# A change to a kernel

A Trainium2 kernel in Tile for eight cores. Each change is traced through the code before it is run; then its result is given, and at the end why.

## The inputs

From the reference program:

~~~python
D_MODEL = 1024
BATCH = 1
SEQ = 2048
DEPTH = 1
CHUNK = 64
N_META = 16
HEAD_DIM = 64
A_HEADS = 8
A_KV_HEADS = 2
A_WINDOW = 128
A_WINDOW_CHUNKS = A_WINDOW // CHUNK
B_HEADS = 8
B_KV_RANK = 128
IDX_HEADS = 8
IDX_DIM = 64
TOPK_MAX = 256
B_Q_BLOCK = 64
D_FF = -(-8 * D_MODEL // (3 * 256)) * 256
DEEPNORM_ALPHA = (2 * DEPTH) ** 0.25
DEEPNORM_BETA = (8 * DEPTH) ** -0.25
A_Q = A_HEADS * HEAD_DIM
A_KV = A_KV_HEADS * HEAD_DIM
B_Q = B_HEADS * HEAD_DIM
IN_COLS = (A_Q, A_KV, A_KV, B_Q, B_KV_RANK, IDX_HEADS * IDX_DIM, IDX_DIM, IDX_HEADS, 2 * D_MODEL)
IN_WIDTH = sum(IN_COLS)
kernel_name = "hybrid_swa_sink_dsa_gated_deepnorm"
_drawn_inputs = setup_float32
def setup_float32(seed: int = 0) -> dict:
    key = jax.random.key(0)
    ks = jax.random.split(key, 24)
    def nrm(k, shape, scale):
        return jax.random.normal(k, shape, jnp.float32) * scale
    beta = DEEPNORM_BETA
    return {
        "x": nrm(ks[0], (BATCH, SEQ, D_MODEL), 1.0),
        "meta_tokens": nrm(ks[1], (N_META, D_MODEL), 1.0),
        "ln0_g": 1.0 + nrm(ks[2], (D_MODEL,), 0.02),
        "ln0_b": nrm(ks[3], (D_MODEL,), 0.02),
        "w_in": nrm(ks[4], (DEPTH, D_MODEL, IN_WIDTH), D_MODEL ** -0.5),
        "b_gate": nrm(ks[5], (DEPTH, 2 * D_MODEL), 0.02),
        "kv_norm_g": 1.0 + nrm(ks[6], (DEPTH, B_KV_RANK), 0.02),
        "w_uk": nrm(ks[7], (DEPTH, B_HEADS, B_KV_RANK, HEAD_DIM), B_KV_RANK ** -0.5),
        "w_uv": nrm(ks[8], (DEPTH, B_HEADS, B_KV_RANK, HEAD_DIM), B_KV_RANK ** -0.5),
        "k_idx_g": 1.0 + nrm(ks[9], (DEPTH, IDX_DIM), 0.02),
        "k_idx_b": nrm(ks[10], (DEPTH, IDX_DIM), 0.02),
        "sinks": nrm(ks[11], (DEPTH, A_HEADS), 0.5),
        "w_o_a": nrm(ks[12], (DEPTH, A_Q, D_MODEL), A_Q ** -0.5 * beta),
        "w_o_b": nrm(ks[13], (DEPTH, B_Q, D_MODEL), B_Q ** -0.5 * beta),
        "w_out": nrm(ks[14], (DEPTH, D_MODEL, D_MODEL), D_MODEL ** -0.5 * beta),
        "ln1_g": 1.0 + nrm(ks[15], (DEPTH, D_MODEL), 0.02),
        "ln1_b": nrm(ks[16], (DEPTH, D_MODEL), 0.02),
        "w_ff_gate": nrm(ks[17], (DEPTH, D_MODEL, D_FF), D_MODEL ** -0.5),
        "w_ff_up": nrm(ks[18], (DEPTH, D_MODEL, D_FF), D_MODEL ** -0.5),
        "w_ff_down": nrm(ks[19], (DEPTH, D_FF, D_MODEL), D_FF ** -0.5 * beta),
        "ln2_g": 1.0 + nrm(ks[20], (DEPTH, D_MODEL), 0.02),
        "ln2_b": nrm(ks[21], (DEPTH, D_MODEL), 0.02),
    }
def setup_float32(seed=0):
    import zlib
    import numpy as np
    out = dict(_drawn_inputs(seed))
    spreads = {}
    factors = {'meta_tokens': 8.0,
     'b_gate': 8.0,
     'kv_norm_g': 8.0,
     'k_idx_g': 5.134,
     'k_idx_b': 6.364,
     'sinks': 8.0,
     'ln1_g': 2.748,
     'ln1_b': 2.729,
     'ln2_g': 2.953,
     'ln2_b': 2.749}
    for name, (base, spread) in spreads.items():
        noise = np.random.default_rng([zlib.crc32(name.encode()), seed]).standard_normal(out[name].shape)
        drawn = base * np.exp(spread * noise) if base else spread * noise
        out[name] = __import__('jax').numpy.asarray(drawn.astype(out[name].dtype))
    for name, factor in factors.items():
        out[name] = (out[name] * factor).astype(out[name].dtype)
    return out
def setup_inputs():
    return {k: jnp.asarray(v).astype(jnp.bfloat16) for k, v in setup_float32(0).items()}
~~~

## The kernel

This version passes the check below. Parts that the changes do not touch are left out, as marked.

~~~python
from contextlib import ExitStack
import numpy as np
import concourse.bass as bass
import concourse.tile as tile
from concourse import mybir
from concourse.kernels.custom_comms.mesh import tile_mesh_allgather_device
BF = mybir.dt.bfloat16
F32 = mybir.dt.float32
ALU = mybir.AluOpType
AF = mybir.ActivationFunctionType
PSUM = bass.MemoryType.PSUM
GROUPS = [list(range(8))]
NIT = 10
NE = 2
TOPK = 256
NEG = -1.0e30
ALPHA = 2.0 ** 0.25
DFF = 2816
SLOPE = [2.0 ** -(h + 1) for h in range(8)]
def input_shard_spec():
    return {}
UNIT = 2.0 ** -100
C_ROW, C_KOWN, C_MASK, C_SWA, C_QSC, C_PW, C_I8, C_END = 0, 8, 264, 520, 936, 940, 956, 972
def _ncols(r, t):
    return (r if t == 0 else 15 - r) * 128 + 144
def _tables():
    tb = np.zeros((8, 128, C_END), np.float32)
    p = np.arange(128)
    for c in range(8):
        for t in range(2):
            b = c if t == 0 else 15 - c
            q = 16 + 128 * b + p
            future = (p[None, :] > p[:, None]) & (p[None, :] // 64 == p[:, None] // 64)
            hidden = p[None, :] // 64 > p[:, None] // 64
            kown = np.where(future, 2 * q[:, None] - q[None, :], q[None, :])
            tb[c, :, C_KOWN + 128 * t:C_KOWN + 128 * t + 128] = -kown * UNIT
            tb[c, :, C_MASK + 128 * t:C_MASK + 128 * t + 128] = np.where(hidden, NEG, -q[None, :] * UNIT)
            halo, meta = q[:64] - 64, np.arange(16)
            k = np.concatenate([q, halo, meta] if t == 0 else [q, meta, halo])
            d = -np.abs(q[:, None] - k[None, :]).astype(np.float32)
            d[:, :128][hidden] = NEG
            hc = slice(128, 192) if t == 0 else slice(144, 208)
            d[64:, hc] = NEG
            if b == 0:
                d[:, hc] = NEG
            tb[c, :, C_SWA + 208 * t:C_SWA + 208 * t + 208] = d
            n_all = _ncols(c, t)
            for half in range(2):
                n = n_all - (64 if half == 0 else 0)
                chi = np.sqrt(max(n_all / TOPK - 1.0, 0.0))
                clo = np.sqrt(max(n_all / max(n - TOPK + 1, 1) - 1.0, 0.0))
                r = slice(64 * half, 64 * half + 64)
                tb[c, r, C_ROW + t] = 0.5 * (chi + clo) * 1.01
                tb[c, r, C_ROW + 2 + t] = 0.5 * (chi - clo)
                tb[c, r, C_ROW + 4 + t] = NEG * 0.1 if n <= TOPK else -NEG
        for j in range(4):
            tb[c, :64, C_QSC + j] = 0.125 / SLOPE[2 * j]
            tb[c, 64:, C_QSC + j] = 0.125 / SLOPE[2 * j + 1]
        tb[c, :, C_PW:C_PW + 16] = 2.0 ** -np.arange(16, dtype=np.float32)
        tb[c, :, C_I8:C_I8 + 16] = np.arange(1, 17, dtype=np.float32)
    kpos = np.concatenate([16 + 128 * j + p for j in list(range(8)) + [15 - r for r in range(1, 8)]] + [np.arange(16)])
    return tb, kpos.astype(np.float64)
def _weave(*gens):
    live = [[g, n, 0] for g, n in gens]
    while live:
        live.sort(key=lambda e: e[2] / e[1])
        e = live[0]
        try:
            next(e[0])
            e[2] += 1
        except StopIteration:
            live.remove(e)
def _chain(*gens):
    for g in gens:
        yield from g
def kernel(tc: tile.TileContext, ins: dict, outs: list) -> None:
    nc = tc.nc
    V, S, G, PE, Y = nc.vector, nc.scalar, nc.gpsimd, nc.tensor, nc.sync
    out = outs[0]
    tb_np, kpos_np = _tables()
    tb_d = nc.inline_tensor(tb_np)
    kneg_d = nc.inline_tensor((kpos_np.reshape(1, -1) * -UNIT).astype(np.float32))
    id_d = nc.inline_tensor(np.eye(128, dtype=np.float32))
    E = mybir.EngineType
    pid = Y.partition_id()
# ... lines 86 to 90 left out
    with es:
        cp = es.enter_context(tc.tile_pool(name="const", bufs=1))
        wp = es.enter_context(tc.tile_pool(name="w8k", bufs=7))
        ps = es.enter_context(tc.tile_pool(name="psum", bufs=2, space=PSUM))
        e2pool = tc.tile_pool(name="early2", bufs=1, side="right")
        e2 = e2pool.__enter__()
        e1pool = tc.tile_pool(name="early1", bufs=1)
        e1 = e1pool.__enter__()
        def big():
            return ps.tile([128, 1024], F32, tag="big", bufs=2, name="big")
        def trb():
            return ps.tile([128, 1024], BF, tag="tr", bufs=2, name="trb")
        def trf():
            return ps.tile([128, 512], F32, tag="tr", bufs=2, name="trf")
        def acc():
            return ps.tile([128, 512], F32, tag="acc", bufs=2, name="acc")
        def accb():
            return ps.tile([128, 1024], BF, tag="acc", bufs=2, name="accb")
        def wload(src_ap, view):
            w = wp.tile([128, 4096], BF, tag="w", name="w")
            Y.dma_start(view(w), src_ap)
            return w
        def v8(w, kb=8):
            return w[:].rearrange("p (kb c) -> p kb c", kb=kb)
        xo = [e1.tile([128, 1024], BF, name=f"xo{t}") for t in range(2)]
        xh = e1.tile([128, 1024], BF, name="xh")
        xm = e1.tile([16, 1024], BF, name="xm")
        prm = e1.tile([18, 128], BF, name="prm")
        idf = cp.tile([128, 128], F32, name="idf")
        idb = cp.tile([128, 128], BF, name="idb")
        wlat = e1.tile([128, 8, 712], BF, name="wlat")
        tb = cp.tile([128, C_END], F32, name="tb")
        kneg = cp.tile([128, 1936], F32, name="kneg")
        kvg = cp.tile([128, 128], BF, name="kvg")
        wuk = e2.tile([128, 8, 64], BF, name="wuk")
        wuv = cp.tile([128, 8, 64], BF, name="wuv")
        bg = e2.tile([1, 2048], BF, name="bg")
        sinkb = e2.tile([128, 8], BF, name="sinkb")
        lng = e1.tile([128, 1024], BF, name="lng")
        lnb = e1.tile([128, 1024], BF, name="lnb")
        ln1g = cp.tile([128, 1024], BF, name="ln1g")
        ln1b = cp.tile([128, 1024], BF, name="ln1b")
# ... lines 133 to 149 left out
        halfc = cp.tile([128, 2], F32, name="halfc")
        V.memset(halfc[:, 0:1], -0.5)
        V.memset(halfc[:, 1:2], 0.5)
        ones1 = cp.tile([1, 128], BF, name="ones1")
        V.memset(ones1[:], 1.0)
        def rstd_of(dst, var_ap, eps):
            n = var_ap.shape[0]
            tmp = cp.tile([128, 1], F32, tag="rs", bufs=4, name="rs")
            V.tensor_scalar(tmp[:n, :], var_ap, eps, None, ALU.add)
            G.tensor_tensor(dst, tmp[:n, :], halfc[:n, 0:1], ALU.pow)
        def ln_stats(src, n, width):
            nch = max(width // 512, 1)
            st = cp.tile([128, nch, 6], F32, tag="bst", bufs=4, name="bst")
            w = width // nch
            for i in range(nch):
                V.bn_stats(st[:n, i, :], src[:n, i * w:(i + 1) * w])
            mv = cp.tile([128, 2], F32, tag="bmv", bufs=8, name="bmv")
            V.bn_aggr(mv[:n, :], st[:n, :, :].rearrange("p a b -> p (a b)"))
            return mv
        hTh = e2.tile([128, 8, 416], BF, name="hTh")
        hTl = e1.tile([128, 8, 272], BF, name="hTl")
        h_tok = [cp.tile([128, 1024], F32, name=f"xn{t}") for t in range(2)]
        gb = cp.tile([128, 18], F32, name="gb")
        gate_scr = cp.tile([1, 16], BF, name="gate_scr")
        def normalized(src, n, xn):
            mv = ln_stats(src, n, 1024)
            rs = cp.tile([128, 1], F32, tag="rsd", bufs=8, name="rsd")
            rstd_of(rs[:n, :], mv[:n, 1:2], 1e-5)
            nb = cp.tile([128, 1], F32, tag="nb", bufs=8, name="nb")
            V.scalar_tensor_tensor(nb[:n, :], mv[:n, 0:1], -1.0, rs[:n, :], ALU.mult, ALU.mult)
            S.activation(xn[:n, :], src[:n, :], AF.Identity, bias=nb[:n, :], scale=rs[:n, :])
        def ln0_own(t):
            pt = big()
            hf = e1.tile([128, 8, 128], F32, tag="hf", bufs=2, name="hf")
            for kb in range(8):
                PE.transpose(pt[:, kb * 128:(kb + 1) * 128], h_tok[t][:, kb * 128:(kb + 1) * 128], idf[:])
            for kb in range(8):
                S.activation(hf[:, kb, :], pt[:, kb * 128:(kb + 1) * 128], AF.Identity, bias=gb[:, 8 + kb:9 + kb], scale=gb[:, kb:kb + 1])
                if kb % 4 == 3:
                    k4 = slice(kb - 3, kb + 1)
                    hh = hTh[:, k4, t * 128:(t + 1) * 128]
                    V.tensor_copy(hh, hf[:, k4, :])
                    V.tensor_sub(hTl[:, k4, t * 128:(t + 1) * 128], hf[:, k4, :], hh)
        def ln0_rest():
            xnh = e1.tile([128, 1024], F32, tag="xnh", name="xnh")
# ... lines 195 to 202 left out
            xnm = e1.tile([16, 1024], F32, tag="xnm", name="xnm")
# ... lines 204 to 207 left out
            hm = e1.tile([128, 8, 16], F32, name="hm")
# ... lines 209 to 212 left out
        wsc = [cp.tile([128, 8], F32, name=f"wsc{t}") for t in range(2)]
        mine = [cp.tile([128, 4, 128], BF, name=f"mine{t}") for t in range(2)]
        mmeta = cp.tile([128, 3, 16], BF, name="mmeta")
        cmeta = cp.tile([16, 128], BF, name="cmeta")
        every = [cp.tile([128, 8, 4, 128], BF, name=f"every{t}") for t in range(2)]
        def latent(t):
# ... lines 219 to 227 left out
            rk = cp.tile([128, 1], F32, tag="rsd", bufs=8, name="rsd")
            rstd_of(rk[:n, :], mv[:n, 1:2], 1e-5)
            junk = e1.tile([128, 128], BF, tag="lj", bufs=2, name="lj")
            ss = cp.tile([128, 1], F32, tag="ss", bufs=4, name="ss")
            S.activation(junk[:n, :], pt[:n, 0:128], AF.Square, scale=128 ** -0.5, accum_out=ss[:n, :])
            rs = cp.tile([128, 1], F32, tag="rsd", bufs=8, name="rsd")
            rstd_of(rs[:n, :], ss[:n, :], 1e-6)
            kn = e1.tile([128, 2, 64], F32, tag="kn", bufs=2, name="kn")
            V.tensor_scalar(kn[:n, :, :], pt[:n, 128:192].unsqueeze(1).to_broadcast([n, 2, 64]), mv[:n, 0:1], rk[:n, :], ALU.subtract, ALU.mult)
            cdst = cmeta[:, :] if meta else mine[t][:, 3, :]
            V.scalar_tensor_tensor(cdst, pt[:n, 0:128], rs[:n, :], kvg[:n, :], ALU.mult, ALU.mult)
            if not meta:
                V.tensor_scalar(wsc[t][:], pt[:, 192:200], 8 ** -0.5 * 64 ** -0.5, None, ALU.mult)
            pk = trf()
            PE.transpose(pk[:, :n], kn[:n, :, :].rearrange("p a b -> p (a b)"), idf[:n, :n])
            dst = (lambda i: mmeta[:, i, :]) if meta else (lambda i: mine[t][:, i, :])
            kf = e1.tile([128, 128], F32, tag="kf", bufs=2, name="kf")
            V.tensor_scalar(kf[:, :n], pk[:, :n], gb[:, 16:17], gb[:, 17:18], ALU.mult, ALU.add)
            V.tensor_copy(dst(0), kf[:, :n])
            V.tensor_sub(dst(1), kf[:, :n], dst(0))
            pc = trb()
            PE.transpose(pc[:, :n], cdst, idb[:n, :n])
            S.copy(dst(2), pc[:, :n])
        qih = cp.tile([128, 4, 2, 128], BF, name="qih")
        qil = cp.tile([128, 4, 2, 128], BF, name="qil")
        def index_queries():
            pt = big()
            for m in range(4):
                o = pt[:, m * 256:(m + 1) * 256]
                for i in range(16):
                    hs = hTh if i < 8 else hTl
                    PE.matmul(o, wlat[:, i % 8, 128 + m * 128:256 + m * 128], hs[:, i % 8, 0:256], start=(i == 0), stop=(i == 15))
                if m % 2:
                    hf = slice(512 * (m // 2), 512 * (m // 2) + 512)
                    qd = qih[:, m - 1:m + 1, :, :].rearrange("p m t c -> p (m t c)")
                    S.copy(qd, pt[:, hf])
                    V.tensor_sub(qil[:, m - 1:m + 1, :, :].rearrange("p m t c -> p (m t c)"), pt[:, hf], qd)
        qlT = cp.tile([128, 8, 2, 128], BF, name="qlT")
        def latent_queries(tp):
            wukT = tp.tile([128, 4, 128], BF, tag="ob", name="wukT")
            qbT = tp.tile([128, 4, 2, 128], BF, tag="on", bufs=2, name="qbT")
            wqb = v8(wload(w_in[:, :, 768:1280], v8))
            pt = accb()
            for m in range(4):
                PE.transpose(pt[:, m * 128:(m + 1) * 128], wuk[:, 2 * m:2 * m + 2, :].rearrange("p h d -> p (h d)"), idb[:])
            V.tensor_copy(wukT[:].rearrange("p m r -> p (m r)"), pt[:, 0:512])
            yield
            for m in range(0, 4, 2):
                pt = acc()
                for i in range(2):
                    for kb in range(8):
                        PE.matmul(pt[:, 256 * i:256 * i + 256], wqb[:, kb, (m + i) * 128:(m + i) * 128 + 128], hTh[:, kb, 0:256], start=(kb == 0), stop=(kb == 7))
                S.copy(qbT[:, m:m + 2, :, :].rearrange("p m t c -> p (m t c)"), pt[:])
                yield
            for m0 in range(0, 4, 2):
                for i in range(2):
                    pq = acc()
                    r = slice(64 * i, 64 * i + 64)
                    for k in range(2):
                        PE.matmul(pq[:, 256 * k:256 * k + 256], wukT[r, m0 + k, :], qbT[r, m0 + k, :, :], start=True, stop=True)
                    for k in range(2):
                        h = 2 * (m0 + k) + i
                        S.activation(qlT[:, h, :, :].rearrange("p t c -> p (t c)"), pq[:, 256 * k:256 * k + 256], AF.Copy, scale=-0.125 * UNIT / SLOPE[h])
                    yield
        sinkf = e2.tile([128, 8], F32, name="sinkf")
        nsink = e2.tile([128, 8], F32, name="nsink")
        kaT = e2.tile([128, 400], BF, name="kaT")
        ksw = e2.tile([128, 400], BF, name="ksw")
        va = e2.tile([128, 2, 2, 128], BF, name="va")
        qaT = e2.tile([128, 4, 2, 128], BF, name="qaT")
        oaT = [cp.tile([128, 4, 128], BF, name=f"oaT{t}") for t in range(2)]
        gt = [cp.tile([128, 2048], BF, name=f"gt{t}") for t in range(2)]
        def window_proj():
            V.tensor_copy(sinkf[:], sinkb[:])
            V.tensor_scalar(nsink[:], sinkb[:], -1.0, None, ALU.mult)
            half_view = lambda w: w[:, 0:2048].rearrange("p (kb c) -> p kb c", kb=8)
            wkv = half_view(wload(w_in[:, :, 512:768], half_view))
            wqa = v8(wload(w_in[:, :, 0:512], v8))
            pt = acc()
            for kb in range(8):
                PE.matmul(pt[:, :400], wkv[:, kb, 0:128], hTh[:, kb, 0:400], start=(kb == 0), stop=(kb == 7))
            S.copy(kaT[:], pt[:, :400])
            for i in range(2):
                Y.dma_start(ksw[64 * i:64 * i + 64, :], kaT[64 - 64 * i:128 - 64 * i, :])
# ... lines 312 to 331 left out
        def gates():
            for cchunk in range(4):
                wgv = v8(wload(w_in[:, :, 1992 + cchunk * 512:1992 + (cchunk + 1) * 512], v8))
                for t in range(2):
                    pt = acc()
                    for kb in range(8):
                        PE.matmul(pt[:], hTh[:, kb, t * 128:t * 128 + 128], wgv[:, kb, :], start=(kb == 0), stop=False)
                    PE.matmul(pt[:], ones1[:, :], bg[:, cchunk * 512:(cchunk + 1) * 512], start=False, stop=True)
                    S.activation(gt[t][:, cchunk * 512:(cchunk + 1) * 512], pt[:], AF.Tanh, scale=0.5)
                    yield
        def window_attn(t, tp):
            nmx = tp.tile([128, 8], F32, tag="nmx", bufs=2, name="nmx")
            sm = tp.tile([128, 8], F32, tag="sm", bufs=2, name="sm")
            pa = tp.tile([128, 8, 208], BF, tag="pa", name="pa")
            for j in range(4):
                for i in range(2):
# ... lines 348 to 353 left out
                    la = tp.tile([128, 208], F32, tag="la", bufs=2, name="la")
# ... lines 355 to 357 left out
            pTo = tp.tile([128, 8, 128], BF, tag="pTo", name="pTo")
            pTe = tp.tile([128, 8, 128], BF, tag="pTe", name="pTe")
# ... lines 360 to 375 left out
            se = tp.tile([128, 8], F32, tag="se", bufs=2, name="se")
# ... lines 377 to 379 left out
            rc = tp.tile([128, 8], F32, tag="rc", bufs=2, name="rc")
            V.reciprocal(rc[:], se[:])
            oa = tp.tile([128, 512], BF, tag="oa", name="oa")
# ... lines 383 to 390 left out
        def window_out():
            woav = v8(wload(ins["w_o_a"][0, :, :].rearrange("(m p) c -> p m c", p=128), lambda w: v8(w, 4)), 4)
            for t in range(2):
                for half in range(2):
                    pt = acc()
                    for m in range(4):
                        PE.matmul(pt[:], oaT[t][:, m, :], woav[:, m, half * 512:(half + 1) * 512], start=(m == 0), stop=(m == 3))
                    hs = slice(half * 512, half * 512 + 512)
                    V.scalar_tensor_tensor(gt[t][:, hs], gt[t][:, hs], 1.0, pt[:], ALU.add, ALU.mult)
                    yield
# ... lines 401 to 429 left out
        obT = [cp.tile([128, 4, 128], BF, name=f"obT{t}") for t in range(2)]
        h1T = cp.tile([128, 8, 256], BF, name="h1T")
        class Core:
            def __init__(self, me, ap):
                self.me, self.ap = me, ap
                self.done = [False, False]
                self.N = [_ncols(me, t) for t in range(2)]
                off = [0, self.N[0]]
                s_all = ap.tile([128, 2208], F32, name="scores")
                self.S = [s_all[:, off[t]:off[t] + self.N[t]] for t in range(2)]
                self.base = self.S
                self.n_sums = [0, 0]
                self.sums = [ap.tile([128, 8], F32, name=f"sums{t}") for t in range(2)]
            def blocks(self, t):
                if t == 0:
                    return [(0, j) for j in range(self.me)]
                return [(0, j) for j in range(8)] + [(1, j) for j in range(self.me + 1, 8)]
            def segments(self, t, kind):
                res, c = [], 0
                runs = []
                for (e, j) in self.blocks(t):
                    if runs and runs[-1][0] == e and runs[-1][2] == j and c % 512:
                        runs[-1][2] += 1
                    else:
                        runs.append([e, j, j + 1, c])
                    c += 128
                for (e, j0, j1, c0) in runs:
                    res.append((c0, (j1 - j0) * 128, every[e][:, j0:j1, kind, :]))
                res.append((c, 128, mine[t][:, kind, :]))
                res.append((c + 128, 16, mmeta[:, kind, :]))
                return res
            def pieces(self, t):
                np_ = self.N[t] - 144
                res = []
                n0 = min(np_, 1024)
                if n0:
                    res.append((0, n0, kneg[:, 0:n0]))
                if np_ > 1024:
                    o = 1024 + self.me * 128
                    res.append((1024, np_ - 1024, kneg[:, o:1920]))
                res.append((np_, 128, tb[:, C_KOWN + 128 * t:C_KOWN + 128 * t + 128]))
                res.append((np_ + 128, 16, kneg[:, 1920:1936]))
                return res
            def groups(self, t):
                N = self.N[t]
                return [(c, min(1024, N - c)) for c in range(0, N, 1024)]
            def index(self, t):
# ... lines 477 to 483 left out
                for m in range(4):
                    for gi, (g0, gw) in enumerate(steps):
# ... lines 486 to 495 left out
                        rl_ = ap.tile([128, 2, 512], F32, tag=("lg", "pT")[turn % 2], bufs=2, name="relu")
# ... lines 497 to 517 left out
                for m in range(4):
                    for step, (lq, kk) in enumerate(((qih, 0), (qil, 0), (qih, 1))):
                        for i in range(2):
                            r = slice(64 * i, 64 * i + 64)
                            PE.matmul(pm[i][:, 16 * m:16 * m + 16], lq[r, m, t, :], mmeta[r, kk, :], start=(step == 0), stop=(step == 2))
                rm = ap.tile([128, 4, 2, 16], F32, tag="rmeta", bufs=1, name="rmeta")
                for i in range(2):
                    S.activation(rm[:, :, i, :], pm[i][:, 0:64].rearrange("p (m c) -> p m c", m=4), AF.Relu)
                V.tensor_tensor(rm[:].rearrange("p m i c -> p (m i) c"), rm[:].rearrange("p m i c -> p (m i) c"), w[:].unsqueeze(2).to_broadcast([128, 8, 16]), ALU.mult)
                sm = St[:, n_key:n_key + 16]
                V.tensor_reduce(sm, rm[:].rearrange("p m i c -> p c (m i)"), mybir.AxisListType.X, ALU.add)
                V.tensor_tensor(sm, sm, kneg[:, 1920:1936], ALU.add)
                ns = self.n_sums[t]
                V.tensor_reduce(self.sums[t][:, ns - 1:ns], sm, mybir.AxisListType.X, ALU.add)
                yield
            def threshold(self, tiles):
                ap, Ns = self.ap, self.N
                sc = {}
                def g(nm, t, w=1):
                    if (nm, t) not in sc:
                        sc[nm, t] = ap.tile([128, w], F32, name=f"{nm}{t}")
                    return sc[nm, t]
                for t in tiles:
                    junk = ap.tile([128, 2064], BF, tag="pexp", bufs=2, name="junk")
                    S.activation(junk[:, :Ns[t]], self.S[t], AF.Square, accum_out=g("sq", t)[:])
                for t in tiles:
                    ng = self.n_sums[t]
                    mean, var, sd, wd = g("mean", t), g("var", t), g("sd", t), g("wd", t)
                    V.tensor_reduce(mean[:], self.sums[t][:, :ng], mybir.AxisListType.X, ALU.add)
                    V.tensor_scalar(mean[:], mean[:], 1.0 / Ns[t], None, ALU.mult)
                    V.tensor_mul(var[:], mean[:], mean[:])
                    V.scalar_tensor_tensor(var[:], g("sq", t)[:], 1.0 / Ns[t], var[:], ALU.mult, ALU.subtract)
                    V.tensor_scalar(var[:], var[:], 1e-12, None, ALU.max)
                    G.tensor_tensor(sd[:], var[:], halfc[:, 1:2], ALU.pow)
                    own = self.S[t][:, Ns[t] - 144:Ns[t] - 16]
                    V.tensor_tensor(own, own, tb[:, C_MASK + 128 * t:C_MASK + 128 * t + 128], ALU.add)
                for t in tiles:
                    V.tensor_mul(g("wd", t)[:], g("sd", t)[:], tb[:, C_ROW + t:C_ROW + t + 1])
                    V.scalar_tensor_tensor(g("tt", t)[:], g("sd", t)[:], tb[:, C_ROW + 2 + t:C_ROW + 3 + t], g("mean", t)[:], ALU.mult, ALU.add)
                    V.tensor_scalar(g("steps", t, 16)[:], tb[:, C_PW:C_PW + 16], g("wd", t)[:, 0:1], None, ALU.mult)
                yield
                nd = [(Ns[t] * 2 // 5) // 4 * 4 for t in range(2)]
                for it in range(NIT):
                    for t in tiles:
                        j1 = ap.tile([128, 2064], BF, tag="pexp", bufs=2, name="junk")
                        n = nd[t]
                        S.activation(j1[:, n:Ns[t]], self.S[t][:, n:], AF.Sign, bias=g("tt", t)[:, 0:1], scale=-1.0, accum_out=g("ca", t)[:])
                        V.tensor_scalar(j1[:, :n], self.S[t][:, :n], g("tt", t)[:, 0:1], 0.0, ALU.is_ge, ALU.add, accum_out=g("cd", t)[:])
                    for t in tiles:
                        V.scalar_tensor_tensor(g("u", t)[:], g("ca", t)[:], -0.5, g("cd", t)[:], ALU.mult, ALU.add)
                    for t in tiles:
                        V.tensor_scalar(g("u", t)[:], g("u", t)[:], TOPK - 0.5 * (Ns[t] - nd[t]) - 0.25, 0.5, ALU.is_ge, ALU.subtract)
                    for t in tiles:
                        V.scalar_tensor_tensor(g("tt", t)[:], g("u", t)[:], g("steps", t)[:, it:it + 1], g("tt", t)[:], ALU.mult, ALU.add)
                    yield
                for t in tiles:
                    St, N = self.S[t], Ns[t]
                    hi, lo, ch, jj, fl, th, m8 = g("hi", t), g("lo", t), g("ch", t), g("jj", t), g("fl", t), g("th", t), g("m8", t, 16)
                    last = g("steps", t)[:, NIT:NIT + 1]
                    V.tensor_add(hi[:], g("tt", t)[:], last)
                    V.tensor_sub(lo[:], g("tt", t)[:], last)
                    cand = ap.tile([128, 2064], F32, tag="lg", bufs=2, name="cand")
                    junk = ap.tile([128, 2064], BF, tag="pexp", bufs=2, name="junk")
                    S.activation(junk[:, :N], St, AF.Sign, bias=hi[:, 0:1], scale=-1.0, accum_out=ch[:])
                    V.tensor_scalar(cand[:, :N], St, hi[:, 0:1], 3.0 * NEG, ALU.is_ge, ALU.mult)
                    V.tensor_tensor(cand[:, :N], cand[:, :N], St, ALU.add)
                    V.max(m8[:, 0:8], cand[:, :N])
                    V.tensor_scalar(jj[:], ch[:], 0.5, TOPK - 0.5 * N, ALU.mult, ALU.add)
                    yield
                    nm = 8
                    if t == 0:
                        cand2 = ap.tile([128, 2064], F32, tag="lg", bufs=2, name="cand2")
                        V.match_replace(cand2[:, :N], m8[:, 0:8], cand[:, :N], 4.0 * NEG)
                        V.max(m8[:, 8:16], cand2[:, :N])
                        nm = 16
                    i8 = tb[:, C_I8:C_I8 + 16]
                    V.scalar_tensor_tensor(fl[:], jj[:], nm + 0.5, lo[:], ALU.is_gt, ALU.mult)
                    oh, oh2 = g("oh", t, 16), g("oh2", t, 16)
                    V.tensor_scalar(lo[:], jj[:], -1.0, None, ALU.add)
                    V.tensor_scalar(oh[:, :nm], i8[:, :nm], jj[:, 0:1], None, ALU.is_le)
                    V.scalar_tensor_tensor(oh[:, :nm], i8[:, :nm], lo[:, 0:1], oh[:, :nm], ALU.is_gt, ALU.mult)
                    V.tensor_tensor_reduce(oh2[:, :nm], oh[:, :nm], m8[:, :nm], 1.0, fl[:, 0:1], ALU.mult, ALU.add, th[:])
                    V.tensor_tensor(th[:], th[:], tb[:, C_ROW + 4 + t:C_ROW + 5 + t], ALU.min)
                    for (c, n, kn) in self.pieces(t):
                        V.scalar_tensor_tensor(self.base[t][:, c:c + n], St[:, c:c + n], th[:, 0:1], kn, ALU.is_lt, ALU.add)
                    yield
            def all_visible(self, t):
                for (c, n, kn) in self.pieces(t):
                    dst = self.base[t][:, c:c + n]
                    if n == 128 and c == self.N[t] - 144:
                        V.scalar_tensor_tensor(dst, tb[:, C_MASK + 128 * t:C_MASK + 128 * t + 128], -1.0, kn, ALU.is_lt, ALU.add)
                    else:
                        V.tensor_copy(dst, kn)
            def attend(self):
                late = None
                for t in range(2):
                    sm = self.ap.tile([128, 8], F32, name=f"smb{t}")
                    on = self.ap.tile([128, 8, 64], F32, tag="on", bufs=2, name="on")
                    for h in range(8):
                        pe = yield from self.logits(t, h, sm)
                        if late is not None:
                            yield from self.context(*late)
                        late = (t, h, pe, sm, on)
                yield from self.context(*late)
            def logits(self, t, h, sm):
                ap, N, base = self.ap, self.N[t], self.base[t]
                kc = self.segments(t, 2)
                lg = ap.tile([128, 2064], F32, tag="lg", bufs=2, name="lg")
                nm = ap.tile([128, 4], F32, tag="nmb", bufs=3, name="nmb")
                gl = self.groups(t)
                for gi, (g0, gw) in enumerate(gl):
                    pt = big() if gw > 16 else acc()
                    for (c, n, rh) in kc:
                        if g0 <= c < g0 + gw:
                            PE.matmul(pt[:, c - g0:c - g0 + n], qlT[:, h, t, :], rh, start=True, stop=True)
                    init = 3.0e38 if gi == 0 else nm[:, gi - 1:gi]
                    V.tensor_tensor_reduce(lg[:, g0:g0 + gw], pt[:, :gw], base[:, g0:g0 + gw], SLOPE[h] / UNIT, init, ALU.add, ALU.min, nm[:, gi:gi + 1])
                pe = ap.tile([128, 2064], BF, tag="pexp", bufs=2, name="pexp")
                ng = len(gl)
                S.activation(pe[:, :N], lg[:, :N], AF.Exp, bias=nm[:, ng - 1:ng], scale=-1.0, accum_out=sm[:, h:h + 1])
                yield
                return pe
            def context(self, t, h, pe, sm, on):
                ap = self.ap
                cb = [(every[e][:, j, 3, :], 128) for (e, j) in self.blocks(t)]
                cb += [(mine[t][:, 3, :], 128), (cmeta[:, :], 16)]
                pT = ap.tile([128, 17, 128], BF, tag="pT", bufs=2, name="pT")
                nb = len(cb)
                for b0 in range(0, nb, 8):
                    pp = trb()
                    nblk = min(8, nb - b0)
                    for i in range(nblk):
                        kk = cb[b0 + i][1]
                        PE.transpose(pp[:kk, i * 128:(i + 1) * 128], pe[:, (b0 + i) * 128:(b0 + i) * 128 + kk], idb[:])
                    full = nblk - (1 if b0 + nblk == nb else 0)
                    cuts = [(0, full, 128)] if full else []
                    if full < nblk:
                        cuts.append((full, nblk, 16))
                    for (i0, i1, kk) in cuts:
                        dst = pT[:kk, b0 + i0:b0 + i1, :].rearrange("p b q -> p (b q)")
                        (V.tensor_copy if b0 == 0 else S.copy)(dst, pp[:kk, i0 * 128:i1 * 128])
                yield
                pc = acc()
                for i, (cv, kk) in enumerate(cb):
                    PE.matmul(pc[:, 0:128], cv, pT[:kk, i, :], start=(i == 0), stop=(i == nb - 1))
                cx = ap.tile([128, 128], BF, tag="cx", bufs=2, name="cx")
                V.tensor_copy(cx[:], pc[:, 0:128])
                PE.matmul(pc[:, 128:192], cx[:], wuv[:, h, :], start=True, stop=True)
                S.copy(on[:, h, :], pc[:, 128:192])
                yield
                if h < 7:
                    return
                rc = ap.tile([128, 8], F32, tag="rcb", bufs=2, name="rcb")
                V.reciprocal(rc[:], sm[:])
                ob = ap.tile([128, 8, 64], BF, tag="ob", bufs=1, name="ob")
                V.tensor_tensor(ob[:], on[:], rc[:].unsqueeze(2).to_broadcast([128, 8, 64]), ALU.mult)
                p3 = trb()
                for m in range(4):
                    PE.transpose(p3[:, m * 128:(m + 1) * 128], ob[:, 2 * m:2 * m + 2, :].rearrange("p h d -> p (h d)"), idb[:])
                V.tensor_copy(obT[t][:].rearrange("p m q -> p (m q)"), p3[:, 0:512])
                self.done[t] = True
                yield
        def layer_norm(src, dst, gb_, bb_):
            mv = ln_stats(src, 128, 1024)
            rs = cp.tile([128, 1], F32, tag="rsd", bufs=8, name="rsd")
            rstd_of(rs[:], mv[:, 1:2], 1e-5)
            V.scalar_tensor_tensor(src[:], src[:], mv[:, 0:1], gb_[:], ALU.subtract, ALU.mult)
            V.scalar_tensor_tensor(dst[:], src[:], rs[:], bb_[:], ALU.mult, ALU.add)
        def mix_out(t, tp):
            wobv = v8(wload(ins["w_o_b"][0, :, :].rearrange("(m p) c -> p m c", p=128), lambda w: v8(w, 4)), 4)
            mixb = tp.tile([128, 1024], BF, tag="mixb", name="mixb")
            for half in range(2):
                pt = acc()
                for m in range(4):
                    PE.matmul(pt[:], obT[t][:, m, :], wobv[:, m, half * 512:(half + 1) * 512], start=(m == 0), stop=(m == 3))
                hs = slice(half * 512, half * 512 + 512)
                mf = tp.tile([128, 512], F32, tag="mf", bufs=1, name="mf")
                V.scalar_tensor_tensor(mf[:], gt[t][:, 1024 + half * 512:1024 + half * 512 + 512], 1.0, pt[:], ALU.add, ALU.mult)
                V.tensor_add(mixb[:, hs], mf[:], gt[t][:, hs])
                yield
            mixT = tp.tile([128, 8, 128], BF, tag="hT", name="mixT")
            p4 = accb()
            for kb in range(8):
                PE.transpose(p4[:, kb * 128:(kb + 1) * 128], mixb[:, kb * 128:(kb + 1) * 128], idb[:])
            S.activation(mixT[:].rearrange("p kb q -> p (kb q)"), p4[:], AF.Copy, scale=0.5)
            yield
            h1 = h_tok[t]
            for half in range(2):
                hs = slice(half * 512, half * 512 + 512)
                wov = v8(wload(ins["w_out"][0, :, hs].rearrange("(kb p) c -> p kb c", p=128), v8))
                pt = acc()
                for kb in range(8):
                    PE.matmul(pt[:], mixT[:, kb, :], wov[:, kb, :], start=(kb == 0), stop=(kb == 7))
                V.scalar_tensor_tensor(h1[:, hs], h1[:, hs], ALPHA, pt[:], ALU.mult, ALU.add)
                yield
            hb = tp.tile([128, 1024], BF, tag="mixb", name="hb")
            layer_norm(h1, hb, ln1g, ln1b)
            yield
            p4 = accb()
            for kb in range(8):
                PE.transpose(p4[:, kb * 128:(kb + 1) * 128], hb[:, kb * 128:(kb + 1) * 128], idb[:])
            S.copy(h1T[:, :, t * 128:(t + 1) * 128], p4[:].rearrange("p (kb q) -> p kb q", kb=8))
            V.tensor_scalar(h1[:], hb[:], ALPHA, None, ALU.mult)
            yield
        e1pool.__exit__(None, None, None)
        Y.dma_start(ln1g[:], ins["ln1_g"][0, :].partition_broadcast(128))
        Y.dma_start(ln1b[:], ins["ln1_b"][0, :].partition_broadcast(128))
        for me in tc.Switch(pids, 8):
            apool = tc.tile_pool(name=f"attn{me}", bufs=1, reuse_waits="tile")
            ap = apool.__enter__()
            core = Core(me, ap)
            tiles = [1] if me == 0 else [0, 1]
            if me == 0:
                core.all_visible(0)
            n_idx = sum(4 * (-(-(core.N[t] - 16) // 512)) + 1 for t in tiles)
            _weave((_chain(*[core.index(t) for t in tiles]), n_idx),
                   (_chain(latent_queries(ap), window_proj(), window_attn(0, ap)), 24))
            _weave((core.threshold(tiles), 12 + 2 * len(tiles)), (_chain(gates(), window_attn(1, ap), window_out()), 20))
            att = core.attend()
            while not core.done[0]:
                next(att)
            _weave((att, 20), (mix_out(0, ap), 7))
            apool.__exit__(None, None, None)
        e2pool.__exit__(None, None, None)
        with tc.tile_pool(name="ffn", bufs=1, side="right", reuse_waits="tile") as fp:
            wdr = ins["w_ff_down"][0, :, :].rearrange("(b p) c -> p b c", p=128)
            wgr = ins["w_ff_gate"][0, :, :].rearrange("(kb p) c -> p kb c", p=128)
            wur = ins["w_ff_up"][0, :, :].rearrange("(kb p) c -> p kb c", p=128)
            ln2g = fp.tile([128, 1024], BF, name="ln2g")
            ln2b = fp.tile([128, 1024], BF, name="ln2b")
            ffT = fp.tile([128, 22, 256], BF, name="ffT")
            sp_order = ExitStack()
            sp_order.enter_context(tc.manual_schedule(engines={E.SP}))
            def ff(q, i2, wgv, wuv_, cols):
# ... lines 752 to 759 left out
                th = fp.tile([128, 512], F32, tag="fth", bufs=2, name="fth")
                S.activation(th[:, :2 * n], pgate, AF.Tanh, scale=0.5)
                u = fp.tile([128, 512], F32, tag="fu", bufs=2, name="fu")
                V.scalar_tensor_tensor(u[:, :2 * n], th[:, :2 * n], 1.0, pup, ALU.add, ALU.mult)
                V.scalar_tensor_tensor(ffT[:, q * 4 + i2:q * 4 + i2 + 2, cols], u[:, :2 * n].rearrange("p (b q) -> p b q", b=2), 0.5,
                                       pgate.rearrange("p (b q) -> p b q", b=2), ALU.mult, ALU.mult)
            def ff_weights(q):
                n = 512 if q < 5 else 256
                view = lambda w: w[:, :8 * n].rearrange("p (kb c) -> p kb c", kb=8)
                return [view(wload(src[:, :, q * 512:q * 512 + n], view)) for src in (wgr, wur)]
            wts = []
            mix1 = mix_out(1, fp)
            for _ in range(5):
                next(mix1)
# ... lines 774 to 793 left out
            for t in range(2):
# ... lines 795 to 802 left out
                o = fp.tile([128, 1024], BF, tag=("mixb", "hT")[t], name="fo")
                layer_norm(h1, o, ln2g, ln2b)
                og = fp.tile([128, 8, 1024], BF, tag="og", bufs=2, name="og")
# ... lines 806 to 810 left out
~~~

## The check

Each version is built for the chip and then run in the instruction-level simulator with its race detector on. The run must end, and the outputs must be finite and agree with the reference within bounds. A version can fail by a data race, a semaphore race, a deadlock, NaN or inf, wrong values, a read of memory that it has not written, or a refusal by the build. The simulator fills memory that was never written with NaN and refuses most reads of bytes that still belong to an earlier tile. Tile gives a tile its slot at its first write; tiles of one tag take their slots in the order in which the code first writes them, while other ready work may be reordered; a deadlock over slots is found when the kernel is built.

## Change 1, to the kernel above

~~~diff
--- before.py
+++ after.py
@@ -20,6 +20,7 @@
 def input_shard_spec():
     return {}
 UNIT = 2.0 ** -100
+BIG = 2.0 ** 80
 C_ROW, C_KOWN, C_MASK, C_SWA, C_QSC, C_PW, C_I8, C_END = 0, 8, 264, 520, 936, 940, 956, 972
 def _ncols(r, t):
     return (r if t == 0 else 15 - r) * 128 + 144
@@ -265,7 +266,7 @@
         qlT = cp.tile([128, 8, 2, 128], BF, name="qlT")
         def latent_queries(tp):
             wukT = tp.tile([128, 4, 128], BF, tag="ob", name="wukT")
-            qbT = tp.tile([128, 4, 2, 128], BF, tag="on", bufs=2, name="qbT")
+            qbT = tp.tile([128, 4, 2, 128], BF, tag="hT", name="qbT")
             wqb = v8(wload(w_in[:, :, 768:1280], v8))
             pt = accb()
             for m in range(4):
@@ -556,19 +557,22 @@
                     V.scalar_tensor_tensor(g("tt", t)[:], g("sd", t)[:], tb[:, C_ROW + 2 + t:C_ROW + 3 + t], g("mean", t)[:], ALU.mult, ALU.add)
                     V.tensor_scalar(g("steps", t, 16)[:], tb[:, C_PW:C_PW + 16], g("wd", t)[:, 0:1], None, ALU.mult)
                 yield
-                nd = [(Ns[t] * 2 // 5) // 4 * 4 for t in range(2)]
-                for it in range(NIT):
+                nd = [(Ns[t] * 9 // 20) // 4 * 4 for t in range(2)]
+                def update(t, it):
+                    u, tt = g("u", t), g("tt", t)
+                    V.scalar_tensor_tensor(u[:], g("ca", t)[:], -0.5, g("cd", t)[:], ALU.mult, ALU.add)
+                    V.tensor_scalar(u[:], u[:], TOPK - 0.5 * (Ns[t] - nd[t]) - 0.25, 0.5, ALU.is_ge, ALU.subtract)
+                    V.scalar_tensor_tensor(tt[:], u[:], g("steps", t)[:, it:it + 1], tt[:], ALU.mult, ALU.add)
+                for it in range(NIT + 1):
                     for t in tiles:
+                        if it:
+                            update(t, it - 1)
+                        if it == NIT:
+                            continue
                         j1 = ap.tile([128, 2064], BF, tag="pexp", bufs=2, name="junk")
                         n = nd[t]
                         S.activation(j1[:, n:Ns[t]], self.S[t][:, n:], AF.Sign, bias=g("tt", t)[:, 0:1], scale=-1.0, accum_out=g("ca", t)[:])
                         V.tensor_scalar(j1[:, :n], self.S[t][:, :n], g("tt", t)[:, 0:1], 0.0, ALU.is_ge, ALU.add, accum_out=g("cd", t)[:])
-                    for t in tiles:
-                        V.scalar_tensor_tensor(g("u", t)[:], g("ca", t)[:], -0.5, g("cd", t)[:], ALU.mult, ALU.add)
-                    for t in tiles:
-                        V.tensor_scalar(g("u", t)[:], g("u", t)[:], TOPK - 0.5 * (Ns[t] - nd[t]) - 0.25, 0.5, ALU.is_ge, ALU.subtract)
-                    for t in tiles:
-                        V.scalar_tensor_tensor(g("tt", t)[:], g("u", t)[:], g("steps", t)[:, it:it + 1], g("tt", t)[:], ALU.mult, ALU.add)
                     yield
                 for t in tiles:
                     St, N = self.S[t], Ns[t]
@@ -579,8 +583,9 @@
                     cand = ap.tile([128, 2064], F32, tag="lg", bufs=2, name="cand")
                     junk = ap.tile([128, 2064], BF, tag="pexp", bufs=2, name="junk")
                     S.activation(junk[:, :N], St, AF.Sign, bias=hi[:, 0:1], scale=-1.0, accum_out=ch[:])
-                    V.tensor_scalar(cand[:, :N], St, hi[:, 0:1], 3.0 * NEG, ALU.is_ge, ALU.mult)
-                    V.tensor_tensor(cand[:, :N], cand[:, :N], St, ALU.add)
+                    V.tensor_scalar(g("hb", t)[:], hi[:], -BIG, None, ALU.mult)
+                    S.activation(cand[:, :N], St, AF.Relu, bias=g("hb", t)[:, 0:1], scale=BIG)
+                    V.tensor_tensor(cand[:, :N], St, cand[:, :N], ALU.subtract)
                     V.max(m8[:, 0:8], cand[:, :N])
                     V.tensor_scalar(jj[:], ch[:], 0.5, TOPK - 0.5 * N, ALU.mult, ALU.add)
                     yield
@@ -609,16 +614,21 @@
                     else:
                         V.tensor_copy(dst, kn)
             def attend(self):
-                late = None
-                for t in range(2):
-                    sm = self.ap.tile([128, 8], F32, name=f"smb{t}")
-                    on = self.ap.tile([128, 8, 64], F32, tag="on", bufs=2, name="on")
-                    for h in range(8):
-                        pe = yield from self.logits(t, h, sm)
-                        if late is not None:
-                            yield from self.context(*late)
-                        late = (t, h, pe, sm, on)
-                yield from self.context(*late)
+                order = [(0, 0), (0, 1), (1, 0), (0, 2), (0, 3), (1, 1), (0, 4), (0, 5), (1, 2), (0, 6), (0, 7)] + [(1, h) for h in range(3, 8)]
+                sm = [self.ap.tile([128, 8], F32, name=f"smb{t}") for t in range(2)]
+                on = [self.ap.tile([128, 8, 64], F32, name=f"on{t}") for t in range(2)]
+                late, later = None, None
+                for (t, h) in order:
+                    pe = yield from self.logits(t, h, sm[t])
+                    if late is not None:
+                        pT = yield from self.transposed(*late[:3])
+                        if later is not None:
+                            yield from self.context(*later)
+                        later = (late[0], late[1], pT, sm[late[0]], on[late[0]])
+                    late = (t, h, pe)
+                pT = yield from self.transposed(*late)
+                yield from self.context(*later)
+                yield from self.context(late[0], late[1], pT, sm[late[0]], on[late[0]])
             def logits(self, t, h, sm):
                 ap, N, base = self.ap, self.N[t], self.base[t]
                 kc = self.segments(t, 2)
@@ -637,10 +647,11 @@
                 S.activation(pe[:, :N], lg[:, :N], AF.Exp, bias=nm[:, ng - 1:ng], scale=-1.0, accum_out=sm[:, h:h + 1])
                 yield
                 return pe
-            def context(self, t, h, pe, sm, on):
-                ap = self.ap
+            def latents(self, t):
                 cb = [(every[e][:, j, 3, :], 128) for (e, j) in self.blocks(t)]
-                cb += [(mine[t][:, 3, :], 128), (cmeta[:, :], 16)]
+                return cb + [(mine[t][:, 3, :], 128), (cmeta[:, :], 16)]
+            def transposed(self, t, h, pe):
+                ap, cb = self.ap, self.latents(t)
                 pT = ap.tile([128, 17, 128], BF, tag="pT", bufs=2, name="pT")
                 nb = len(cb)
                 for b0 in range(0, nb, 8):
@@ -655,8 +666,12 @@
                         cuts.append((full, nblk, 16))
                     for (i0, i1, kk) in cuts:
                         dst = pT[:kk, b0 + i0:b0 + i1, :].rearrange("p b q -> p (b q)")
-                        (V.tensor_copy if b0 == 0 else S.copy)(dst, pp[:kk, i0 * 128:i1 * 128])
-                yield
+                        (V.tensor_copy if t and b0 == 0 else S.copy)(dst, pp[:kk, i0 * 128:i1 * 128])
+                yield
+                return pT
+            def context(self, t, h, pT, sm, on):
+                ap, cb = self.ap, self.latents(t)
+                nb = len(cb)
                 pc = acc()
                 for i, (cv, kk) in enumerate(cb):
                     PE.matmul(pc[:, 0:128], cv, pT[:kk, i, :], start=(i == 0), stop=(i == nb - 1))
@@ -693,7 +708,7 @@
                 hs = slice(half * 512, half * 512 + 512)
                 mf = tp.tile([128, 512], F32, tag="mf", bufs=1, name="mf")
                 V.scalar_tensor_tensor(mf[:], gt[t][:, 1024 + half * 512:1024 + half * 512 + 512], 1.0, pt[:], ALU.add, ALU.mult)
-                V.tensor_add(mixb[:, hs], mf[:], gt[t][:, hs])
+                (V if t else G).tensor_tensor(mixb[:, hs], mf[:], gt[t][:, hs], ALU.add)
                 yield
             mixT = tp.tile([128, 8, 128], BF, tag="hT", name="mixT")
             p4 = accb()
@@ -717,7 +732,7 @@
             for kb in range(8):
                 PE.transpose(p4[:, kb * 128:(kb + 1) * 128], hb[:, kb * 128:(kb + 1) * 128], idb[:])
             S.copy(h1T[:, :, t * 128:(t + 1) * 128], p4[:].rearrange("p (kb q) -> p kb q", kb=8))
-            V.tensor_scalar(h1[:], hb[:], ALPHA, None, ALU.mult)
+            G.tensor_scalar(h1[:], hb[:], ALPHA, None, ALU.mult)
             yield
         e1pool.__exit__(None, None, None)
         Y.dma_start(ln1g[:], ins["ln1_g"][0, :].partition_broadcast(128))
@@ -736,7 +751,7 @@
             att = core.attend()
             while not core.done[0]:
                 next(att)
-            _weave((att, 20), (mix_out(0, ap), 7))
+            _weave((att, 12), (mix_out(0, ap), 7))
             apool.__exit__(None, None, None)
         e2pool.__exit__(None, None, None)
         with tc.tile_pool(name="ffn", bufs=1, side="right", reuse_waits="tile") as fp:
~~~

### Trace

1. The hunks, in diff order.
   - `BIG = 2.0 ** 80` is a new constant.
   - `qbT` moves from tag "on" (bufs=2) to tag "hT" in `ap`.
   - `nd` goes from 2/5 to 9/20 of N. The bisection loop becomes `NIT + 1` trips, with `update(t, it - 1)` at the head.
   - The push-down of `cand` becomes a ScalarE Relu with new tile `g("hb", t)`, then a subtract.
   - `attend` interleaves the two tiles. `sm` and `on` are per-tile lists, and `context` splits into `transposed` and `context`.
   - The tile 0 copies of `pp` all go to ScalarE.
   - `mixb` add (t=0) and `h1` scaling move to GpSimd. The weave weight goes from 20 to 12.

2. `qbT` under "hT". `qbT` is 4·2·128·2 = 2048 bytes per partition, and `mixT` `[128, 8, 128]` BF is also 2048. In `ap`, "hT" has the pool's one buffer. Could `mixT` wait on a `qbT` that is never released? `qbT` is last read by `PE.matmul(pq..., qbT[r, m0 + k, :, :]...)` in the first weave, which runs dry before `mix_out(0, ap)` begins. First writes are `qbT`, then `mixT`, and the release has no dependence on `mixT`. Closed.

3. Space. The old "on" tag held two slots of 2048 bytes. Now `on0` and `on1` are 2048 each, and "hT" already existed at 2048. The growth is `hb0` and `hb1`, one float each before padding. No sum is needed.

4. Bisection loop.
   - Trip it=0: no update, scans for both tiles.
   - Trip it=1: `update(t, 0)` uses `steps[:, 0:1]`, then scans.
   - Trip it=5: update 4, then scan.
   - Trip it=10: `update(t, 9)`, then `continue`.
   - That is ten scans and ten updates, as before, and `last = steps[:, NIT:NIT + 1]` still follows the last step.

   In `update`, `ca` and `cd` are read before the same tile's next scan rewrites them. These are tracked tiles, so Tile supplies the waits. `tt` is written after the earlier ScalarE bias read, which is a tracked WAR.

5. Does the new `nd` keep the count right? For N=2064: 2064·9//20 = 928, a multiple of 4, leaving 1136 for ScalarE. For N=272: 122 becomes 120. The ScalarE sum is less minus greater over N−nd, so cd − 0.5·ca = count_ge − 0.5·(N−nd). The constant `TOPK - 0.5 * (Ns[t] - nd[t]) - 0.25` uses the same `nd`. The two slices `j1[:, n:Ns[t]]` and `j1[:, :n]` are disjoint. Yields are 1 + 11 + 2·len(tiles), matching `12 + 2 * len(tiles)`.

6. New `cand`: hb = −2^80·hi is written by VectorE before the ScalarE read, and it is a [128,1] fp32 bias, which is legal.
   - For s < hi the affine result is negative, Relu gives 0, and `St - 0` keeps s exactly, including tie-break parts of size k·2^-100.
   - For s > hi the difference is at least about one ulp. Scaling by a power of two is exact, so with hi near 1e-3 the push is about 1e-10·1.2e24 = 1e14. With hi near 1e-8 it is still about 2^30.
   - Pushed entries therefore lie far under any score of order one, and a difference of tens gives about 1e25, which is finite.

7. Do hidden keys overflow? `own` had the table's NEG added, so s = −1e30 there, and 2^80·s ≈ −1.2e54 exceeds fp32. The affine value is −inf, and the bias is finite, so no inf − inf arises. The Trainium skill's activation-table page says ±∞ after the affine takes the function's special result; for Relu it gives no value, but the function at −∞ is 0. The stored value is then 0 and `cand` stays −1e30. The −inf is never stored in a tile. A small residual risk lies in how that special value is evaluated.

8. Pushed entries now rank above hidden ones (−1e14 to −1e25 against −1e30), where before they ranked below. Can the selected entry be a pushed one? The pick is the jj-th below hi, with jj = TOPK − greater.
   - Rows with n > TOPK visible have n − greater > jj entries below hi, so entry jj is a true score.
   - The only n ≤ TOPK in a thresholded tile is 208 (me=1, t=0, half 0). There jj ≥ 48, above nm = 16, so `oh` is all zero, `fl` is `lo`, and the min with −1e29 applies.

   Unselected entries are multiplied by 0 and are finite. Closed.

9. s == hi exactly: `is_ge` excluded it, while Relu gives 0 and keeps it. Sign gives 0 there, jj is a half-integer, and the floor pick would be one rank early. This needs an accidental bit-equal score among a few thousand rows, costing one key in a row. It is not systematic.

10. `attend` order: eight (0,h) in rising h, (1,0) to (1,2) mixed in, then (1,3) to (1,7), 16 in all. In trip k the order is logits k, transposed k−1, context k−2.
   - Trip 0: only pe0.
   - Trip 1: pe1, pT0, and `later` is None.
   - Trip 2: pe2, pT1, context 0.
   - Trip 15: pe15, pT14, context 13. The tail does pT15, context 14, context 15.

   Each `later` tuple is (t, h, pT, sm[t], on[t]), matching `context(self, t, h, pT, sm, on)`.

11. Slots. "pexp" has 2: pe_k needs pe_{k−2} released, whose reader transposed k−2 came in trip k−1. "pT" has 2: pT_{k−1} needs pT_{k−3}, read by context k−3 in trip k−1. "lg" is read by the Exp of its own call. "nmb" has 3 and is local to a call. "acc" use in `context` opens and ends within one yield segment. No cycle of waits arises.

12. `on[t]` with one slot each: `on0` columns h=0..7 are all written by `S.copy(on[:, h, :], ...)` before the h=7 multiply, since contexts keep the list order and h rises per tile. `sm[t]` columns 0..7 are likewise all written, by the Exp's `accum_out`. No unwritten byte is read. `ob` shares its tag with `wukT`, finished long before.

13. `done[0]` is set in context (0,7), index 10, run in trip 12. `mix_out(0)` starts after it, so `obT[0]` is issued before its readers. Roughly 13 yields of `att` remain, and the weight 12 only sets the ratio. `_weave` drains both.

14. Tile 0 copies on ScalarE read PSUM as bf16 and write SBUF, which is legal. For me=0, nb=2: the cuts are (0,1,128) and (1,2,16), and both land in `pT` ranges that context reads with the same kk.

15. GpSimd operands: `mf`, `gt` and `mixb` are SBUF, as are `h1` and `hb`. The Trainium skill's PSUM page bars GpSimd only from PSUM. `mf` with bufs=1 is rewritten by VectorE in the second half after the GpSimd read, a tracked release. The `h1` write follows `layer_norm`'s reads of `h1`, tracked too, and its neighbour GpSimd instructions (`rstd_of` pow) touch other tiles. Mixed fp32/bf16 elementwise inputs are ordinary fp32 compute.

16. Weighing: no fault follows on any schedule. The riskiest new access is the Relu over hidden keys, where the affine reaches −inf. It is closed by `AF.Relu` returning 0 and the subtract `St, cand[:, :N]` leaving −1e30. Exact equality with hi is second and rare. The forecast is a pass.

Verdict before the run: it passes the check (chance of passing: 85 in 100).

### Result

The version produced NaN or inf.

~~~text
concourse.bass_interp.WorkerFailure: Worker process crashed during simulation: 1 (exit code 1), 2 (exit code 1), 3 (exit code 1), 4 (exit code 1), 5 (exit code 1), 6 (exit code 1), 7 (exit code 1), 8 (exit code 1)
Worker 1 raised bass_rust.NonfiniteError: dt.float32@scores_601_set+144:[[2208, 128], [1, 2064]]_scaled_and_biased has 4096 nonfinite elements, 1.550387596899225%
(The other workers' errors are in this exception's `raised`, and on stderr.)
~~~

## Trying a fix

Step 7 found this overflow and dismissed it. `scores_601_set+144`, 2064 wide, is tile 1 at me=0. The 4096 elements are 64 rows times 64 hidden keys at `NEG`, scaled by `BIG`. The repair forms `cand` from the finite `Sign` result in `junk`, since no single scale suits both hidden keys at `NEG` and near ties.

~~~diff
--- before.py
+++ after.py
@@ -21,5 +21,4 @@
     return {}
 UNIT = 2.0 ** -100
-BIG = 2.0 ** 80
 C_ROW, C_KOWN, C_MASK, C_SWA, C_QSC, C_PW, C_I8, C_END = 0, 8, 264, 520, 936, 940, 956, 972
 def _ncols(r, t):
@@ -584,7 +583,5 @@
                     junk = ap.tile([128, 2064], BF, tag="pexp", bufs=2, name="junk")
                     S.activation(junk[:, :N], St, AF.Sign, bias=hi[:, 0:1], scale=-1.0, accum_out=ch[:])
-                    V.tensor_scalar(g("hb", t)[:], hi[:], -BIG, None, ALU.mult)
-                    S.activation(cand[:, :N], St, AF.Relu, bias=g("hb", t)[:, 0:1], scale=BIG)
-                    V.tensor_tensor(cand[:, :N], St, cand[:, :N], ALU.subtract)
+                    V.scalar_tensor_tensor(cand[:, :N], junk[:, :N], -3.0 * NEG, St, ALU.mult, ALU.min)
                     V.max(m8[:, 0:8], cand[:, :N])
                     V.tensor_scalar(jj[:], ch[:], 0.5, TOPK - 0.5 * N, ALU.mult, ALU.add)
~~~

`Sign` sees only finite values. Its +1 becomes 3e30, so the minimum keeps the score exactly, hidden ones included; its -1 becomes -3e30, below every hidden key. `cand` thus agrees with the count in `ch`. The bf16 signs are exact, and one small tile per threshold goes away. A score equal to `hi` becomes at most 0, a rare case. The remaining risk is a second fault in the interleaved `attend` or the GpSimd lines, unseen so far. Chance of passing: 88 in 100.

The patched version passed the check.

The run confirms that the threshold passes without the Relu, and with it the rest of the change in this combination; no hunk was tested alone, and the patched version was not run on a chip. The patch cures the fault. It gives up the ScalarE push-down, and `cand` now waits for the Sign into `junk`. "`cand` thus agrees with the count in `ch`" fails for a score equal to `hi`, which `ch` counts as half.

## Why change 1 failed

The deciding rule comes from the message: the simulator refuses a nonfinite value after scale and bias, before the function. Earlier, `cand` was formed by a compare and an addition of `3.0 * NEG`, about -3e30, and the Sign activations scaled by -1.0, so nothing took the mask past fp32's range. Relu's special result for -inf is likely 0 on a chip (not run); then `cand` would be as intended there.

The trace in hindsight. Step 7 had the right arithmetic and closed it with "The −inf is never stored in a tile", which assumed that only stored values are inspected. Tile 1 is thresholded on every core and has hidden keys, so the refusal was certain on all eight. Step 16 rightly ranked this access as the riskiest, yet repeated the error by calling it closed and forecasting a pass.

The counts of steps 4, 5 and 10 hold: ten scans and updates, `nd` of 928 and 120, the sixteen-trip pipeline. The tie of step 9 changes in the patched version: a score equal to `hi` becomes the smaller of 0 and itself. With a negative `hi` it stays, and the pick is one rank early as step 9 says. With a positive `hi` it drops to 0, and the pick is right as long as the entry picked lies above 0.

To carry over. When a mask or push-down is moved into a ScalarE activation, multiply the sentinel of largest magnitude in the input by the scale and add the bias: this simulator refuses a nonfinite intermediate even when the function would map it to a finite result.
